# A change to a kernel

A Trainium2 kernel in Tile. Each change is traced through the code before it is run; then its result is given, and at the end why.

## The reference

~~~python
import numpy as np
def setup_inputs():
    batch, heads, seq, dim = 8, 12, 512, 64
    depth = int(np.log2(seq))
    return {
        "Q": np.random.randn(batch, heads, seq, dim).astype(np.float32),
        "K": np.random.randn(batch, heads, seq, dim).astype(np.float32),
        "V": np.random.randn(batch, heads, seq, dim).astype(np.float32),
    }
def reference(Q: np.ndarray, K: np.ndarray, V: np.ndarray) -> np.ndarray:
    batch, heads, seq, dim = Q.shape
    scale = 1.0 / np.sqrt(dim)
    mask = np.zeros((seq, seq))
    for i in range(seq):
        mask[i, i] = 1
        parent = i
        while parent > 0:
            parent = (parent - 1) // 2
            mask[i, parent] = 1
    scores = np.einsum('bhqd,bhkd->bhqk', Q, K) * scale
    scores = scores + (1 - mask) * (-1e9)
    weights = np.exp(scores - np.max(scores, axis=-1, keepdims=True))
    weights = weights / (np.sum(weights, axis=-1, keepdims=True) + 1e-10)
    return np.einsum('bhqk,bhkd->bhqd', weights, V).astype(np.float32)
import numpy as _np_drawn
_drawn = setup_inputs
def setup_inputs():
    _np_drawn.random.seed(105976188)
    return _drawn()
~~~

## The kernel

This version passes the check below.

~~~python
from contextlib import ExitStack
import numpy as np
import ml_dtypes
import concourse.bass as bass
import concourse.tile as tile
from concourse import bass_utils, mybir
from concourse._compat import with_exitstack
CODE = 2048.0
CODE_ROWS = 40
NOUT = 22
BEHIND = 48
UNITS = (
    ("A", 0), ("B", 0), ("L", 3), ("L", 1), ("A", 3), ("B", 3),
    ("T", 0), ("T", 3), ("T", 2), ("T", 1),
    ("A", 2), ("B", 2), ("L", 0), ("L", 2), ("A", 1), ("B", 1),
)
ROWS = {"T": 0, "L": 32, "A": 64, "B": 96}
TOP = 6
TILE2 = (0, 12, 10, 2)
SELF = (2, 3, 2, 3)
ORDER = (2, 0, 3, 1)
PLACE = (1, 3, 0, 2)
def _psum_unit(u):
    return 9 * (u % 2) + u // 2
def _slot_layout(t):
    found = sorted((_psum_unit(u), ROWS[kind]) for u, (kind, s) in enumerate(UNITS) if s == t)
    return [r for _, r in found], [u for u, _ in found]
def _nodes(u0):
    return np.concatenate(
        [4 * (ROWS[kind] + np.arange(32)) + t for kind, t in UNITS[u0:u0 + 4]]
    )
def _path(n):
    return [1.0 if c == "1" else -1.0 for c in bin(n + 1)[3:]]
def _mask_codes():
    k1 = np.zeros((64, 128), np.float32)
    q1 = np.zeros((64, 4, 128), np.float32)
    k2 = np.zeros((64, 128), np.float32)
    q2 = np.zeros((64, 4, 128), np.float32)
    def key(codes, row, bits, col, node):
        path = _path(node)
        assert len(path) <= bits
        codes[row:row + len(path), col] = np.array(path) * CODE
        codes[row + bits, col] = -len(path) * CODE
    def query(codes, row, bits, col, node):
        path = _path(node)[:bits]
        codes[(slice(row, row + len(path)),) + col] = path
        codes[(row + bits,) + col] = 1.0
    for c, node in enumerate(_nodes(TOP)):
        key(k1, 0, 7, c, node)
    for t in range(4):
        for c, node in enumerate(_nodes(TILE2[t])):
            key(k2, 10 * t, 9, c, node)
        for p in range(128):
            node = 4 * p + t
            query(q1, 0, 7, (PLACE[t], p), node)
            if p >= 32:
                query(q2, 10 * (SELF[t] if p < 64 else t), 9, (PLACE[t], p), node)
    return np.concatenate([k1, q1.reshape(64, -1), k2, q2.reshape(64, -1)], axis=1)
EYE = ((0, 1, 2), (2, 3, 2), (6, -2, -1), (0, 3, 2), (1, 2, 1))
def _eye_twice():
    return np.concatenate([np.eye(128, dtype=np.float32)] * 2, axis=1)
@with_exitstack
def kernel_body(
    ctx: ExitStack,
    tc: tile.TileContext,
    Q: bass.AP,
    K: bass.AP,
    V: bass.AP,
    out: bass.AP,
):
    nc = tc.nc
    B, H, S, D = Q.shape
    P = nc.NUM_PARTITIONS
    assert S == 512 and D == 64 and P == 128 and (B * H) % 4 == 0
    scale = float(1.0 / np.sqrt(D))
    NH = B * H
    NQ = NH // 4
    NP = 2 * NQ
    KB, VB = 8, 16
    assert NH % VB == 0
    fp32 = mybir.dt.float32
    bf16 = mybir.dt.bfloat16
    AF = mybir.ActivationFunctionType
    ALU = mybir.AluOpType
    Qr = Q.rearrange("b h (p t) d -> p (b h) (t d)", t=4)
    Kr = K.rearrange("b h (p t) d -> p (b h) (t d)", t=4)
    Vr = V.rearrange("b h (p t) d -> p (b h) (t d)", t=4)
    Or = out.rearrange("b h (p t) d -> p (b h) (t d)", t=4)
    perm_dram = nc.inline_tensor(_eye_twice().astype(ml_dtypes.bfloat16), name="tree_eye")
    code_dram = nc.inline_tensor(
        _mask_codes()[0:CODE_ROWS].astype(ml_dtypes.bfloat16), name="tree_codes"
    )
    ctx.enter_context(tc.manual_schedule())
    consts = ctx.enter_context(tc.tile_pool(name="consts", bufs=1))
    loads = ctx.enter_context(tc.tile_pool(name="loads", bufs=4))
    vloads = ctx.enter_context(tc.tile_pool(name="vloads", bufs=3))
    work = ctx.enter_context(tc.tile_pool(name="work", bufs=4))
    etpool = ctx.enter_context(tc.tile_pool(name="etpool", bufs=3))
    small = ctx.enter_context(tc.tile_pool(name="small", bufs=4))
    opool = ctx.enter_context(tc.tile_pool(name="opool", bufs=NOUT))
    psS = ctx.enter_context(tc.tile_pool(name="psS", bufs=1, space=bass.MemoryType.PSUM))
    psT = ctx.enter_context(tc.tile_pool(name="psT", bufs=1, space=bass.MemoryType.PSUM))
    psO = ctx.enter_context(tc.tile_pool(name="psO", bufs=1, space=bass.MemoryType.PSUM))
    ptile = consts.tile([P, 256], bf16)
    codes = consts.tile([P, 1280], bf16)
    first = {}
    for name, src in (("K", Kr), ("Q", Qr)):
        first[name] = consts.tile([P, 2, 4, D], fp32, name=f"first{name}")
    def first_load(eng, name, src):
        eng.dma_start(
            out=first[name][:, :, :, :].rearrange("p h t d -> p h (t d)"), in_=src[:, 0:2, :]
        )
    first_load(nc.sync, "K", Kr)
    nc.scalar.dma_start(out=ptile[:, :], in_=perm_dram.ap())
    first_load(nc.scalar, "Q", Qr)
    nc.sync.dma_start(out=codes[0:CODE_ROWS, :], in_=code_dram.ap())
    eye = ptile[:, 0:256]
    def eye_blocks(first, x, y):
        return bass.AP(
            eye.tensor, eye.offset + 32 * first,
            [list(eye.ap[0]), [32 * x, 2], [32 * y, 2], [1, 32]],
        )
    qperm, *perms = [eye_blocks(*e) for e in EYE]
    k1code = codes[:, 0:128]
    q1code = codes[:, 128:640]
    k2code = codes[:, 640:768]
    q2code = codes[:, 768:1280]
    idle = consts.tile([P, 512], bf16)
    nc.vector.memset(idle[:, :], 0.0)
    warm = small.tile([P, 1], fp32, name="warm")
    nc.vector.memset(warm[:, :], 0.0)
    nc.scalar.activation(out=warm[:, :], in_=warm[:, :], func=AF.Exp, scale=scale)
    nc.scalar.copy(out=codes[64:64 + CODE_ROWS, :], in_=codes[0:CODE_ROWS, :])
    NV = 2
    NE = 3
    vts, e2s = [], []
    for n in range(NE):
        e2_n = consts.tile([P, 2, 4, 128], bf16, name=f"e2_{n}")
        nc.vector.memset(e2_n[:, :, :, 0:32], 0.0)
        e2s.append(e2_n)
    for n in range(NV):
        vt_n = consts.tile([P, VB, 5, D + 2], bf16, name=f"vt{n}")
        nc.vector.memset(vt_n[:, :, :, D:D + 1], 1.0)
        vts.append(vt_n)
    qsts, ksts, vsts = {}, {}, {}
    issued = {(name, h) for name in ("kst", "qst") for h in (0, 1)}
    qTs, kTs, kqps, obs, ets, ofs = {}, {}, {}, {}, {}, {}
    def load(kept, pool, name, size, src, h0, n):
        b = h0 // size
        issued.update((name, h) for h in range(h0, h0 + n))
        if b not in kept:
            kept[b] = pool.tile([P, size, 4, D], bf16, name=name)
        return nc.gpsimd.dma_start(
            out=kept[b][:, h0 % size:h0 % size + n, :, :].rearrange("p h t d -> p h (t d)"),
            in_=src[:, h0:h0 + n, :],
        )
    def load_k(h0, n):
        return load(ksts, loads, "kst", KB, Kr, h0, n)
    def load_q(h0, n):
        return load(qsts, loads, "qst", KB, Qr, h0, n)
    def load_v(h0, n):
        return load(vsts, vloads, "vst", VB, Vr, h0, n)
    def spread(copy, o, part, h0, h1):
        vt, vst = vts[o % NV], vsts[o]
        assert all(("vst", VB * o + h) in issued for h in range(h0, h1))
        if part < 4:
            first, slot, step = ((2, 0, 3), (2, 2, -1), (1, 3, -3), (1, 1, 1))[part]
            src = vst[32:64, h0:h1, slot, :]
            src = bass.AP(
                src.tensor, src.offset, [list(src.ap[0]), list(src.ap[1]), [step * D, 2], [1, D]]
            )
            dst = vt[32 * part:32 * part + 32, h0:h1, first:first + 3:2, 0:D]
        elif part < 6:
            r = part - 4
            src = vst[64:128, h0:h1, r:3 + r:2, :]
            dst = vt[64 * r:64 * r + 64, h0:h1, 1 + r:4 + r:2, 0:D]
        else:
            j = part - 6
            src = vst[0:32, h0:h1, UNITS[TOP + j][1], :]
            dst = vt[32 * j:32 * j + 32, h0:h1, 0, 0:D]
        return copy(out=dst, in_=src)
    def spread_top(o, h0=0, h1=VB):
        for part in range(6, 10):
            spread(nc.gpsimd.tensor_copy, o, part, h0, h1)
    def transpose_one(dst, i, a, t, units, st, perm):
        step = units[1] - units[0]
        if units[2] - units[1] == step:
            dst = dst[64 * a:64 * a + 64, units[0]:units[3] + 1:step, :]
        else:
            gap = units[2] - units[0]
            dst = dst[64 * a:64 * a + 64, units[0]:units[0] + 2 * gap, :].rearrange(
                "p (x y) c -> p x y c", x=2
            )[:, :, 0:2, :]
        nc.tensor.transpose(
            out=dst, in_=st[2 * i // KB][:, 2 * i % KB + a, t, :], identity=perm
        )
    def transpose(i, halves=(0, 1)):
        if 0 in halves:
            kqps[i] = psT.tile([P, 2, 32, 32], bf16, name="kqp")
        kqp = kqps[i]
        assert all((n, 2 * i + a) in issued for n in ("kst", "qst") for a in range(2))
        for t in range(4 if 0 in halves else 0):
            for a in range(2):
                transpose_one(kqp[:, 0, :, :], i, a, t, _slot_layout(t)[1], ksts, perms[t])
        for x, t in enumerate(ORDER if 1 in halves else ()):
            for a in range(2):
                transpose_one(
                    kqp[:, 1, :, :], i, a, t, [2 * x, 2 * x + 1, 2 * x + 9, 2 * x + 10],
                    qsts, qperm,
                )
    def evac(i):
        kq = work.tile([P, 2, 16, 32], bf16, name="kq")
        kTs[i] = kq[:, 0, :, :]
        qTs[i] = kq[:, 1, :, :].rearrange("p (t u) c -> p t (u c)", t=4)
        src = kqps[i][:, :, 0:18, :]
        src = bass.AP(
            src.tensor, src.offset,
            [list(src.ap[0]), [1024, 2], [32, 8], [9 * 32, 2], [1, 32]],
        )
        nc.vector.tensor_copy(
            out=kq[:, :, :, :].rearrange("p k (x y) c -> p k x y c", y=2), in_=src
        )
    def keys(i, a, u):
        return kTs[i][64 * a:64 * a + 64, u:u + 4, :].rearrange("p u c -> p (u c)")
    def scores1(i):
        sp = psS.tile([P, 2, 512], fp32, name="s1")
        for a in range(2):
            nc.tensor.matmul(
                out=sp[:, a, :], lhsT=k1code[64 * a:64 * a + CODE_ROWS, :],
                rhs=q1code[64 * a:64 * a + CODE_ROWS, :], start=True, stop=False,
            )
        for a in range(2):
            nc.tensor.matmul(
                out=sp[:, a, :], lhsT=keys(i, a, TOP),
                rhs=qTs[i][64 * a:64 * a + 64, :, :].rearrange("p t c -> p (t c)"),
                start=False, stop=True,
            )
        et = etpool.tile([P, 2, 4, 128], bf16, name="e1")
        nc.scalar.activation(
            out=et[:, :, :, :].rearrange("p a t c -> p (a t c)"),
            in_=sp[:, :, :].rearrange("p a c -> p (a c)"),
            func=AF.Exp, scale=scale,
        )
        ets[i] = et
    def scores2(i):
        sp = psS.tile([P, 2, 4, 128], fp32, name="s2")
        flat = sp[:, :, :, :].rearrange("p a t c -> p a (t c)")
        for a in range(2):
            nc.tensor.matmul(
                out=flat[:, a, 32:512], lhsT=k2code[64 * a:64 * a + CODE_ROWS, :],
                rhs=q2code[64 * a:64 * a + CODE_ROWS, 32:512], start=True, stop=False,
            )
        for t, lo, hi in ((2, 32, 192), (0, 192, 256), (3, 288, 448), (1, 448, 512)):
            for a in range(2):
                nc.tensor.matmul(
                    out=flat[:, a, lo:hi], lhsT=keys(i, a, TILE2[t]),
                    rhs=qTs[i][64 * a:64 * a + 64, :, :].rearrange("p t c -> p (t c)")[:, lo:hi],
                    start=False, stop=t == 1,
                )
        nc.scalar.activation(
            out=e2s[i % NE][:, :, :, 32:128].rearrange("p a t c -> p (a t) c"),
            in_=sp[:, :, :, 32:128].rearrange("p a t c -> p (a t) c"),
            func=AF.Exp, scale=scale,
        )
    def values(i):
        if i < NP - 1:
            obs[i] = ob = psO.tile([P, 2, 512], fp32, name="ob")
        else:
            obs[i] = ob = psS.tile([P, 2, 512], fp32, name="s1")
        e1, e2, vt = ets[i], e2s[i % NE], vts[(2 * i // VB) % NV]
        def product(e, a, t, tile_v, lo=0, hi=128, **flags):
            nc.tensor.matmul(
                out=ob[lo:hi, a, 65 * t:65 * t + 65],
                lhsT=e[:, a, PLACE[t], lo:hi],
                rhs=vt[:, 2 * i % VB + a, tile_v, 0:D + 1],
                **flags,
            )
        def halves(a):
            for t in (0, 1):
                product(e2, a, t, 1 + SELF[t], 0, 64, start=False, stop=t == 1)
                product(e2, a, t, 1 + t, 64, 128, start=False, stop=t == 1)
        for a in range(2):
            for t in range(4):
                product(e1, a, t, 0, start=t == 0, stop=False)
            for t in (2, 3):
                product(e2, a, t, 1 + t, start=False, stop=False)
            if i == NP - 1:
                halves(a)
        if i < NP - 1:
            for a in range(2):
                halves(a)
    def norm(i):
        q, r = divmod(i, 2)
        if r == 0:
            ofs[q] = opool.tile([P, 4, 4, D], fp32, name="of")
        o4 = obs[i][:, :, 0:260].rearrange("p a (t c) -> p a t c", c=D + 1)
        rec = small.tile([P, 2, 4, 1], fp32, name="rec")
        for a, n in ((0, 2),) if i < NP - 1 else ((0, 1), (1, 1)):
            nc.vector.reciprocal(out=rec[:, a:a + n, :, :], in_=o4[:, a:a + n, :, D:D + 1])
            nc.vector.tensor_tensor(
                out=ofs[q][:, 2 * r + a:2 * r + a + n, :, :],
                in0=o4[:, a:a + n, :, 0:D],
                in1=rec[:, a:a + n, :, :].to_broadcast([P, n, 4, D]),
                op=ALU.mult,
            )
    def store(eng, q, h0=0, n=4):
        return eng.dma_start(
            out=Or[:, 4 * q + h0:4 * q + h0 + n, :],
            in_=ofs[q][:, h0:h0 + n, :, :].rearrange("p h t d -> p h (t d)"),
        )
    def pool_program():
        ops = [
            (load_k, 2, 2), (load_q, 2, 2), (load_v, 0, 8), (load_k, 4, 4),
            (load_q, 4, 2), (load_q, 6, 2), (load_k, 8, 4), (load_k, 12, 2),
            (load_q, 8, 4), (load_v, 8, 8), (load_k, 14, 2), (load_q, 12, 4),
            (load_q, 16, 8), (load_v, 16, 2), (load_k, 16, 4), (load_v, 18, 2),
            (load_v, 20, 4), (load_v, 24, 8), (load_k, 20, 4), (load_q, 24, 8),
            (load_k, 24, 8), (load_v, 32, 4), (load_v, 36, 4), (load_k, 32, 2),
            (load_v, 40, 8), (load_k, 34, 2), (load_k, 36, 4), (load_q, 32, 8),
        ]
        loaded, stored = 48, 0
        for h in range(40, NH, KB):
            ops += [(load_k, h, KB), (load_q, h, KB)]
            while loaded < min(h + 24, NH):
                ops.append((load_v, loaded, KB))
                loaded += KB
            if True and h % VB == KB:
                ops.append((spread_top, h // VB))
            while 4 * stored + 4 + BEHIND <= h + KB:
                ops.append((store, nc.gpsimd, stored))
                stored += 1
        ops += [(store, nc.gpsimd, q) for q in range(stored, NQ - 1)]
        return ops
    def ready(op, i):
        f, args = op[0], op[1:]
        if f in (load_k, load_q):
            return 2 * (i + 3) >= args[0] + args[1] - 4 * KB
        if f is load_v:
            return 2 * i >= args[0] + args[1] - 3 * VB
        if f is spread_top:
            return 2 * i >= VB * (args[0] + 1 - NV)
        return 2 * i >= 4 * (args[1] + 1)
    BY_VECTOR = {
        0: [(0, 0, 0, 8), (0, 7, 0, 8), (0, 2, 0, 8), (0, 6, 0, 8), (0, 9, 0, 4), (0, 3, 0, 8), (0, 8, 4, 8)],
        1: [(0, 4, 4, 8)],
        2: [(0, 1, 4, 8), (0, 4, 8, 16)],
        3: [(0, 5, 8, 16)],
        4: [(0, 7, 8, 16), (0, 3, 8, 16), (0, 0, 8, 16)],
        6: [(1, 1, 0, 8), (1, 7, 0, 8)],
        7: [(1, 5, 0, 16)],
        8: [(1, 6, 0, 16), (1, 9, 0, 8), (1, 0, 0, 8), (1, 9, 8, 16), (1, 8, 0, 8), (1, 3, 0, 8)],
        9: [(1, 1, 8, 12), (1, 3, 8, 16), (1, 8, 8, 16)],
        10: [(1, 1, 12, 16)],
        11: [(1, 0, 8, 16), (1, 4, 8, 16)],
        13: [(2, 2, 0, 16)],
        14: [(2, 3, 0, 16), (2, 1, 0, 8), (2, 0, 0, 16)],
        15: [(2, 4, 0, 16), (2, 5, 0, 16)],
        17: [(2, 1, 12, 16)],
    }
    BY_SCALAR = {
        0: [(0, 8, 0, 4), (0, 1, 0, 4), (0, 4, 0, 4), (0, 5, 0, 8)],
        2: [(0, 9, 4, 8)],
        3: [(0, 1, 8, 12), (0, 9, 8, 16)],
        4: [(0, 8, 8, 16), (0, 2, 8, 16), (0, 6, 8, 12)],
        5: [(0, 6, 12, 16)],
        6: [(0, 1, 12, 16)],
        7: [(1, 4, 0, 8), (1, 2, 0, 8)],
        10: [(1, 2, 8, 16)],
        12: [(1, 7, 8, 16)],
        13: [(2, 1, 8, 12)],
    }
    STEADY_VECTOR = {2: [(0, 0, 16)], 3: [(1, 0, 16)], 4: [(2, 0, 16)], 5: [(3, 0, 16)], 6: [(4, 0, 16)], 7: [(5, 0, 16)]}
    STEADY_SCALAR = {}
    def spread_by(copy, table, steady, i):
        o, j = divmod(i, 8)
        todo = table.get(i, [])
        if 3 <= o + 1 < NH // VB:
            todo = todo + [(o + 1,) + piece for piece in steady.get(j, [])]
        for args in todo:
            spread(copy, *args)
    program = pool_program()
    def pool(i):
        while program and ready(program[0], i):
            op = program.pop(0)
            op[0](*op[1:])
    def spin(name, n):
        pool, shape = (psS, [P, 2, 512]) if name == "s1" else (psO, [P, 2, 512])
        tile = pool.tile(shape, fp32, name=name)
        for _ in range(n):
            nc.tensor.matmul(
                out=tile[:, 0, :], lhsT=idle[:, 0:128], rhs=idle[:, :], start=True, stop=True
            )
    spin("s1", 9)
    for kept, name, src in ((ksts, "kst", "K"), (qsts, "qst", "Q")):
        kept[0] = loads.tile([P, KB, 4, D], bf16, name=name)
        nc.vector.tensor_copy(out=kept[0][:, 0:2, :, :], in_=first[src][:, :, :, :])
    FIRST = ['XKSQ', 'SKXQDVAT', 'SVAKQ', 'STV', 'SKQV', 'STVD', 'SVT', 'SVKQ', 'SVDKQX']
    pool(-1)
    transpose(0)
    evac(0)
    done, valued = 1, False
    for i in range(NP + 1):
        steps = FIRST[i] if i < len(FIRST) else "SVT"
        for step in steps:
            if step == "S" and i < NP:
                scores1(i)
                scores2(i)
            if step == "V" and i >= 1:
                values(i - 1)
                norm(i - 1)
                valued = True
            if step == "T" and done < NP:
                transpose(done)
                evac(done)
                done += 1
            if step == "K":
                transpose(done, (0,))
            if step == "Q":
                transpose(done, (1,))
                evac(done)
                done += 1
            if step == "X":
                spin("s1" if valued else "ob", 2)
            if step == "D":
                spread_by(nc.vector.tensor_copy, BY_VECTOR, STEADY_VECTOR, i)
            if step == "A":
                spread_by(nc.scalar.copy, BY_SCALAR, STEADY_SCALAR, i)
        if "D" not in steps:
            spread_by(nc.vector.tensor_copy, BY_VECTOR, STEADY_VECTOR, i)
        if "A" not in steps:
            spread_by(nc.scalar.copy, BY_SCALAR, STEADY_SCALAR, i)
        pool(i)
        if i == NP - 1:
            store(nc.sync, NQ - 1, 0, 2)
    assert not program
    store(nc.sync, NQ - 1, 2, 1)
    store(nc.scalar, NQ - 1, 3, 1)
_INS = ['Q', 'K', 'V']
_OUTS = [((8, 12, 512, 64), 'float32')]
def kernel(**inputs):
    import numpy as _np
    import concourse.bacc as _bacc
    import concourse.tile as _tile
    from concourse import mybir as _mybir
    from concourse.bass_utils import run_bass_kernel_spmd as _run
    nc = _bacc.Bacc("TRN2", target_bir_lowering=False, num_devices=1)
    arrays, args = {}, []
    for name in _INS:
        a = _np.ascontiguousarray(inputs[name])
        if a.dtype.kind in "iu":
            a = a.astype(_np.int64)
        arrays[f"in_{name}_dram"] = a
        args.append(nc.dram_tensor(f"in_{name}_dram", a.shape, _mybir.dt.from_np(a.dtype), kind="ExternalInput").ap())
    for i, (shape, dtype) in enumerate(_OUTS):
        dt = _mybir.dt.from_np(_np.dtype(dtype))
        args.append(nc.dram_tensor(f"out_{i}_dram", shape, dt, kind="ExternalOutput").ap())
    with _tile.TileContext(nc) as tc:
        kernel_body(tc, *args)
    r = _run(nc, [arrays], core_ids=[0])
    got = tuple(r.results[0][f"out_{i}_dram"] for i in range(len(_OUTS)))
    return got[0]
~~~

## The check

Each version is built for the chip and then run in the instruction-level simulator with its race detector on. The run must end, and the outputs must be finite and agree with the reference within bounds. A version can fail by a data race, a semaphore race, a deadlock, NaN or inf, wrong values, a read of memory that it has not written, or a refusal by the build. The simulator fills memory that was never written with NaN and refuses most reads of bytes that still belong to an earlier tile. Tile gives a tile its slot at its first write; tiles of one tag take their slots in the order in which the code first writes them, while other ready work may be reordered; a deadlock over slots is found when the kernel is built.

## Change 1, to the kernel above

~~~diff
--- before.py
+++ after.py
@@ -7,8 +7,9 @@
 from concourse._compat import with_exitstack
 CODE = 2048.0
 CODE_ROWS = 40
-NOUT = 22
-BEHIND = 48
+NOUT = 10
+BEHIND = 64
+COARSE = range(4, 12)
 UNITS = (
     ("A", 0), ("B", 0), ("L", 3), ("L", 1), ("A", 3), ("B", 3),
     ("T", 0), ("T", 3), ("T", 2), ("T", 1),
@@ -77,6 +78,7 @@
     NQ = NH // 4
     NP = 2 * NQ
     KB, VB = 8, 16
+    GP = KB // 2
     assert NH % VB == 0
     fp32 = mybir.dt.float32
     bf16 = mybir.dt.bfloat16
@@ -85,6 +87,7 @@
     Qr = Q.rearrange("b h (p t) d -> p (b h) (t d)", t=4)
     Kr = K.rearrange("b h (p t) d -> p (b h) (t d)", t=4)
     Vr = V.rearrange("b h (p t) d -> p (b h) (t d)", t=4)
+    Qc = Q.rearrange("b h (p s) d -> (b h p) (s d)", s=16)
     Or = out.rearrange("b h (p t) d -> p (b h) (t d)", t=4)
     perm_dram = nc.inline_tensor(_eye_twice().astype(ml_dtypes.bfloat16), name="tree_eye")
     code_dram = nc.inline_tensor(
@@ -94,15 +97,17 @@
     consts = ctx.enter_context(tc.tile_pool(name="consts", bufs=1))
     loads = ctx.enter_context(tc.tile_pool(name="loads", bufs=4))
     vloads = ctx.enter_context(tc.tile_pool(name="vloads", bufs=3))
-    work = ctx.enter_context(tc.tile_pool(name="work", bufs=4))
+    work = ctx.enter_context(tc.tile_pool(name="work", bufs=2))
     etpool = ctx.enter_context(tc.tile_pool(name="etpool", bufs=3))
     small = ctx.enter_context(tc.tile_pool(name="small", bufs=4))
     opool = ctx.enter_context(tc.tile_pool(name="opool", bufs=NOUT))
+    olast = ctx.enter_context(tc.tile_pool(name="olast", bufs=GP))
     psS = ctx.enter_context(tc.tile_pool(name="psS", bufs=1, space=bass.MemoryType.PSUM))
     psT = ctx.enter_context(tc.tile_pool(name="psT", bufs=1, space=bass.MemoryType.PSUM))
     psO = ctx.enter_context(tc.tile_pool(name="psO", bufs=1, space=bass.MemoryType.PSUM))
     ptile = consts.tile([P, 256], bf16)
     codes = consts.tile([P, 1280], bf16)
+    qcoarse = consts.tile([P, 2, 4, 4, 32], bf16)
     first = {}
     for name, src in (("K", Kr), ("Q", Qr)):
         first[name] = consts.tile([P, 2, 4, D], fp32, name=f"first{name}")
@@ -142,6 +147,13 @@
         vt_n = consts.tile([P, VB, 5, D + 2], bf16, name=f"vt{n}")
         nc.vector.memset(vt_n[:, :, :, D:D + 1], 1.0)
         vts.append(vt_n)
+    def head(i, a):
+        g, x = divmod(i, GP)
+        return KB * g + GP * a + x if g in COARSE else 2 * i + a
+    def code_order(rows):
+        for n, code in enumerate((q1code, q2code)):
+            src = code[rows:rows + CODE_ROWS, :].rearrange("r (t p x) -> r x t p", t=4, x=4)
+            nc.gpsimd.tensor_copy(out=qcoarse[rows:rows + CODE_ROWS, n, :, :, :], in_=src)
     qsts, ksts, vsts = {}, {}, {}
     issued = {(name, h) for name in ("kst", "qst") for h in (0, 1)}
     qTs, kTs, kqps, obs, ets, ofs = {}, {}, {}, {}, {}, {}
@@ -157,7 +169,16 @@
     def load_k(h0, n):
         return load(ksts, loads, "kst", KB, Kr, h0, n)
     def load_q(h0, n):
-        return load(qsts, loads, "qst", KB, Qr, h0, n)
+        if h0 // KB not in COARSE:
+            return load(qsts, loads, "qst", KB, Qr, h0, n)
+        assert n == KB
+        g = h0 // KB
+        issued.update(("qst", h) for h in range(h0, h0 + n))
+        qsts[g] = loads.tile([P, 2, 16, D], bf16, name="qst")
+        return nc.gpsimd.dma_start(
+            out=qsts[g][:, :, :, :].rearrange("p g s d -> p g (s d)"),
+            in_=Qc[32 * h0:32 * (h0 + n), :].rearrange("(g r) c -> r g c", g=2),
+        )
     def load_v(h0, n):
         return load(vsts, vloads, "vst", VB, Vr, h0, n)
     def spread(copy, o, part, h0, h1):
@@ -182,7 +203,7 @@
     def spread_top(o, h0=0, h1=VB):
         for part in range(6, 10):
             spread(nc.gpsimd.tensor_copy, o, part, h0, h1)
-    def transpose_one(dst, i, a, t, units, st, perm):
+    def transpose_one(dst, a, units, src, perm):
         step = units[1] - units[0]
         if units[2] - units[1] == step:
             dst = dst[64 * a:64 * a + 64, units[0]:units[3] + 1:step, :]
@@ -191,77 +212,119 @@
             dst = dst[64 * a:64 * a + 64, units[0]:units[0] + 2 * gap, :].rearrange(
                 "p (x y) c -> p x y c", x=2
             )[:, :, 0:2, :]
-        nc.tensor.transpose(
-            out=dst, in_=st[2 * i // KB][:, 2 * i % KB + a, t, :], identity=perm
-        )
+        nc.tensor.transpose(out=dst, in_=src, identity=perm)
     def transpose(i, halves=(0, 1)):
+        g, x = divmod(i, GP)
+        coarse = g in COARSE
         if 0 in halves:
             kqps[i] = psT.tile([P, 2, 32, 32], bf16, name="kqp")
         kqp = kqps[i]
-        assert all((n, 2 * i + a) in issued for n in ("kst", "qst") for a in range(2))
+        assert all(("kst", head(i, a)) in issued for a in range(2))
+        assert all(("qst", h) in issued for h in (range(KB * g, KB * g + KB) if coarse else (2 * i, 2 * i + 1)))
         for t in range(4 if 0 in halves else 0):
             for a in range(2):
-                transpose_one(kqp[:, 0, :, :], i, a, t, _slot_layout(t)[1], ksts, perms[t])
-        for x, t in enumerate(ORDER if 1 in halves else ()):
+                transpose_one(
+                    kqp[:, 0, :, :], a, _slot_layout(t)[1], ksts[g][:, head(i, a) % KB, t, :], perms[t]
+                )
+        for y, t in enumerate(ORDER if 1 in halves else ()):
             for a in range(2):
-                transpose_one(
-                    kqp[:, 1, :, :], i, a, t, [2 * x, 2 * x + 1, 2 * x + 9, 2 * x + 10],
-                    qsts, qperm,
-                )
+                if coarse:
+                    transpose_one(
+                        kqp[:, 1, :, :], a, [y // 2 + 9 * (y % 2) + 2 * h for h in range(4)],
+                        qsts[g][:, a, 4 * x + t, :], eye[:, 0:128],
+                    )
+                else:
+                    transpose_one(
+                        kqp[:, 1, :, :], a, [2 * y, 2 * y + 1, 2 * y + 9, 2 * y + 10],
+                        qsts[g][:, 2 * i % KB + a, t, :], qperm,
+                    )
+    kqgs = {}
     def evac(i):
-        kq = work.tile([P, 2, 16, 32], bf16, name="kq")
-        kTs[i] = kq[:, 0, :, :]
-        qTs[i] = kq[:, 1, :, :].rearrange("p (t u) c -> p t (u c)", t=4)
+        g, x = divmod(i, GP)
+        if x == 0:
+            kqgs[g] = work.tile([P, GP, 2, 16, 32], bf16, name="kq")
         src = kqps[i][:, :, 0:18, :]
         src = bass.AP(
             src.tensor, src.offset,
             [list(src.ap[0]), [1024, 2], [32, 8], [9 * 32, 2], [1, 32]],
         )
         nc.vector.tensor_copy(
-            out=kq[:, :, :, :].rearrange("p k (x y) c -> p k x y c", y=2), in_=src
+            out=kqgs[g][:, x, :, :, :].rearrange("p k (x y) c -> p k x y c", y=2), in_=src
         )
     def keys(i, a, u):
-        return kTs[i][64 * a:64 * a + 64, u:u + 4, :].rearrange("p u c -> p (u c)")
+        g, x = divmod(i, GP)
+        return kqgs[g][64 * a:64 * a + 64, x, 0, u:u + 4, :].rearrange("p u c -> p (u c)")
+    def columns(g, whole, lo, hi):
+        whole = whole.rearrange("p (x c) -> p x c", x=4)
+        if g in COARSE:
+            return whole[:, :, lo // 4:hi // 4]
+        return whole.rearrange("p x c -> p (x c)")[:, lo:hi]
+    def queries(i, a, lo, hi):
+        g, x = divmod(i, GP)
+        rows = slice(64 * a, 64 * a + 64)
+        if g in COARSE:
+            return kqgs[g][rows, :, 1, 4 * x:4 * x + 4, :].rearrange("p x t c -> p x (t c)")[
+                :, :, lo // 4:hi // 4
+            ]
+        return kqgs[g][rows, x, 1, :, :].rearrange("p u c -> p (u c)")[:, lo:hi]
+    def query_codes(i, a, n, lo, hi):
+        g = i // GP
+        rows = slice(64 * a, 64 * a + CODE_ROWS)
+        if g in COARSE:
+            whole = qcoarse[rows, n, :, :, :].rearrange("p x t c -> p (x t c)")
+        else:
+            whole = (q1code, q2code)[n][rows, :]
+        return columns(g, whole, lo, hi)
     def scores1(i):
+        g = i // GP
         sp = psS.tile([P, 2, 512], fp32, name="s1")
         for a in range(2):
             nc.tensor.matmul(
-                out=sp[:, a, :], lhsT=k1code[64 * a:64 * a + CODE_ROWS, :],
-                rhs=q1code[64 * a:64 * a + CODE_ROWS, :], start=True, stop=False,
+                out=columns(g, sp[:, a, :], 0, 512), lhsT=k1code[64 * a:64 * a + CODE_ROWS, :],
+                rhs=query_codes(i, a, 0, 0, 512), start=True, stop=False,
             )
         for a in range(2):
             nc.tensor.matmul(
-                out=sp[:, a, :], lhsT=keys(i, a, TOP),
-                rhs=qTs[i][64 * a:64 * a + 64, :, :].rearrange("p t c -> p (t c)"),
-                start=False, stop=True,
+                out=columns(g, sp[:, a, :], 0, 512), lhsT=keys(i, a, TOP),
+                rhs=queries(i, a, 0, 512), start=False, stop=True,
             )
         et = etpool.tile([P, 2, 4, 128], bf16, name="e1")
-        nc.scalar.activation(
-            out=et[:, :, :, :].rearrange("p a t c -> p (a t c)"),
-            in_=sp[:, :, :].rearrange("p a c -> p (a c)"),
-            func=AF.Exp, scale=scale,
-        )
+        if g in COARSE:
+            dst = et[:, :, :, :].rearrange("p a t (c x) -> p a (t c) x", x=4)
+            src = sp[:, :, :].rearrange("p a (x c) -> p a c x", x=4)
+        else:
+            dst = et[:, :, :, :].rearrange("p a t c -> p (a t c)")
+            src = sp[:, :, :].rearrange("p a c -> p (a c)")
+        nc.scalar.activation(out=dst, in_=src, func=AF.Exp, scale=scale)
         ets[i] = et
     def scores2(i):
+        g = i // GP
         sp = psS.tile([P, 2, 4, 128], fp32, name="s2")
         flat = sp[:, :, :, :].rearrange("p a t c -> p a (t c)")
         for a in range(2):
             nc.tensor.matmul(
-                out=flat[:, a, 32:512], lhsT=k2code[64 * a:64 * a + CODE_ROWS, :],
-                rhs=q2code[64 * a:64 * a + CODE_ROWS, 32:512], start=True, stop=False,
+                out=columns(g, flat[:, a, :], 32, 512), lhsT=k2code[64 * a:64 * a + CODE_ROWS, :],
+                rhs=query_codes(i, a, 1, 32, 512), start=True, stop=False,
             )
         for t, lo, hi in ((2, 32, 192), (0, 192, 256), (3, 288, 448), (1, 448, 512)):
             for a in range(2):
                 nc.tensor.matmul(
-                    out=flat[:, a, lo:hi], lhsT=keys(i, a, TILE2[t]),
-                    rhs=qTs[i][64 * a:64 * a + 64, :, :].rearrange("p t c -> p (t c)")[:, lo:hi],
-                    start=False, stop=t == 1,
+                    out=columns(g, flat[:, a, :], lo, hi), lhsT=keys(i, a, TILE2[t]),
+                    rhs=queries(i, a, lo, hi), start=False, stop=t == 1,
                 )
-        nc.scalar.activation(
-            out=e2s[i % NE][:, :, :, 32:128].rearrange("p a t c -> p (a t) c"),
-            in_=sp[:, :, :, 32:128].rearrange("p a t c -> p (a t) c"),
-            func=AF.Exp, scale=scale,
-        )
+        dst, src = e2s[i % NE][:, :, :, 32:128], sp[:, :, :, 32:128]
+        if g in COARSE:
+            src = sp[:, :, :, :].rearrange("p a x (t c) -> p a t c x", t=4)[:, :, :, 8:32, :]
+            pieces = [
+                (dst[:, a, :, :].rearrange("p t (c x) -> p t c x", x=4), src[:, a, :, :, :])
+                for a in range(2)
+            ]
+        else:
+            pieces = [
+                (dst.rearrange("p a t c -> p (a t) c"), src.rearrange("p a t c -> p (a t) c"))
+            ]
+        for dst, src in pieces:
+            nc.scalar.activation(out=dst, in_=src, func=AF.Exp, scale=scale)
     def values(i):
         if i < NP - 1:
             obs[i] = ob = psO.tile([P, 2, 512], fp32, name="ob")
@@ -272,7 +335,7 @@
             nc.tensor.matmul(
                 out=ob[lo:hi, a, 65 * t:65 * t + 65],
                 lhsT=e[:, a, PLACE[t], lo:hi],
-                rhs=vt[:, 2 * i % VB + a, tile_v, 0:D + 1],
+                rhs=vt[:, head(i, a) % VB, tile_v, 0:D + 1],
                 **flags,
             )
         def halves(a):
@@ -290,23 +353,38 @@
             for a in range(2):
                 halves(a)
     def norm(i):
-        q, r = divmod(i, 2)
-        if r == 0:
-            ofs[q] = opool.tile([P, 4, 4, D], fp32, name="of")
+        g = i // GP
+        if i >= NP - GP:
+            ofs[i] = olast.tile([P, 2, 4, D], fp32, name="ol")
+        elif i % GP == 0:
+            ofs[g] = opool.tile([P, KB, 4, D], fp32, name="of")
         o4 = obs[i][:, :, 0:260].rearrange("p a (t c) -> p a t c", c=D + 1)
         rec = small.tile([P, 2, 4, 1], fp32, name="rec")
+        first, last = head(i, 0) % KB, head(i, 1) % KB
         for a, n in ((0, 2),) if i < NP - 1 else ((0, 1), (1, 1)):
             nc.vector.reciprocal(out=rec[:, a:a + n, :, :], in_=o4[:, a:a + n, :, D:D + 1])
+            if i >= NP - GP:
+                dst = ofs[i][:, a:a + n, :, :]
+            elif n == 2:
+                dst = ofs[g][:, first:last + 1:last - first, :, :]
             nc.vector.tensor_tensor(
-                out=ofs[q][:, 2 * r + a:2 * r + a + n, :, :],
+                out=dst,
                 in0=o4[:, a:a + n, :, 0:D],
                 in1=rec[:, a:a + n, :, :].to_broadcast([P, n, 4, D]),
                 op=ALU.mult,
             )
     def store(eng, q, h0=0, n=4):
+        h = 4 * q + h0
         return eng.dma_start(
-            out=Or[:, 4 * q + h0:4 * q + h0 + n, :],
-            in_=ofs[q][:, h0:h0 + n, :, :].rearrange("p h t d -> p h (t d)"),
+            out=Or[:, h:h + n, :],
+            in_=ofs[h // KB][:, h % KB:h % KB + n, :, :].rearrange("p h t d -> p h (t d)"),
+        )
+    def store_pair(eng, i, a=0, n=2):
+        h0, h1 = head(i, 0), head(i, 1)
+        heads = slice(h0, h1 + 1, h1 - h0) if n == 2 else slice(head(i, a), head(i, a) + 1)
+        return eng.dma_start(
+            out=Or[:, heads, :],
+            in_=ofs[i][:, a:a + n, :, :].rearrange("p h t d -> p h (t d)"),
         )
     def pool_program():
         ops = [
@@ -315,8 +393,8 @@
             (load_q, 8, 4), (load_v, 8, 8), (load_k, 14, 2), (load_q, 12, 4),
             (load_q, 16, 8), (load_v, 16, 2), (load_k, 16, 4), (load_v, 18, 2),
             (load_v, 20, 4), (load_v, 24, 8), (load_k, 20, 4), (load_q, 24, 8),
-            (load_k, 24, 8), (load_v, 32, 4), (load_v, 36, 4), (load_k, 32, 2),
-            (load_v, 40, 8), (load_k, 34, 2), (load_k, 36, 4), (load_q, 32, 8),
+            (load_k, 24, 8), (load_v, 32, 8), (load_k, 32, 4), (code_order, 0),
+            (load_k, 36, 4), (load_q, 32, 8), (code_order, 64), (load_v, 40, 8),
         ]
         loaded, stored = 48, 0
         for h in range(40, NH, KB):
@@ -324,22 +402,27 @@
             while loaded < min(h + 24, NH):
                 ops.append((load_v, loaded, KB))
                 loaded += KB
-            if True and h % VB == KB:
+            if h % VB == KB:
                 ops.append((spread_top, h // VB))
             while 4 * stored + 4 + BEHIND <= h + KB:
                 ops.append((store, nc.gpsimd, stored))
                 stored += 1
-        ops += [(store, nc.gpsimd, q) for q in range(stored, NQ - 1)]
+        ops += [(store, nc.gpsimd, q) for q in range(stored, NQ - 2)]
+        ops += [(store_pair, nc.gpsimd, i) for i in (NP - 4, NP - 3)]
         return ops
     def ready(op, i):
         f, args = op[0], op[1:]
         if f in (load_k, load_q):
-            return 2 * (i + 3) >= args[0] + args[1] - 4 * KB
+            return 2 * done >= args[0] + args[1] - 4 * KB
+        if f is code_order:
+            return True
         if f is load_v:
             return 2 * i >= args[0] + args[1] - 3 * VB
         if f is spread_top:
             return 2 * i >= VB * (args[0] + 1 - NV)
-        return 2 * i >= 4 * (args[1] + 1)
+        if f is store_pair:
+            return i > args[1]
+        return i >= GP * (args[1] // 2 + 1)
     BY_VECTOR = {
         0: [(0, 0, 0, 8), (0, 7, 0, 8), (0, 2, 0, 8), (0, 6, 0, 8), (0, 9, 0, 4), (0, 3, 0, 8), (0, 8, 4, 8)],
         1: [(0, 4, 4, 8)],
@@ -352,9 +435,10 @@
         9: [(1, 1, 8, 12), (1, 3, 8, 16), (1, 8, 8, 16)],
         10: [(1, 1, 12, 16)],
         11: [(1, 0, 8, 16), (1, 4, 8, 16)],
-        13: [(2, 2, 0, 16)],
-        14: [(2, 3, 0, 16), (2, 1, 0, 8), (2, 0, 0, 16)],
-        15: [(2, 4, 0, 16), (2, 5, 0, 16)],
+        13: [(2, 2, 0, 8)],
+        14: [(2, 3, 0, 16), (2, 1, 0, 8)],
+        15: [(2, 0, 0, 16), (2, 4, 0, 16)],
+        16: [(2, 5, 0, 16), (2, 2, 8, 16)],
         17: [(2, 1, 12, 16)],
     }
     BY_SCALAR = {
@@ -394,13 +478,15 @@
     for kept, name, src in ((ksts, "kst", "K"), (qsts, "qst", "Q")):
         kept[0] = loads.tile([P, KB, 4, D], bf16, name=name)
         nc.vector.tensor_copy(out=kept[0][:, 0:2, :, :], in_=first[src][:, :, :, :])
+    TWICE = (12, 14)
     FIRST = ['XKSQ', 'SKXQDVAT', 'SVAKQ', 'STV', 'SKQV', 'STVD', 'SVT', 'SVKQ', 'SVDKQX']
+    done = 1
     pool(-1)
     transpose(0)
     evac(0)
-    done, valued = 1, False
+    valued = False
     for i in range(NP + 1):
-        steps = FIRST[i] if i < len(FIRST) else "SVT"
+        steps = FIRST[i] if i < len(FIRST) else "SVTT" if i in TWICE else "SVT"
         for step in steps:
             if step == "S" and i < NP:
                 scores1(i)
@@ -431,10 +517,10 @@
             spread_by(nc.scalar.copy, BY_SCALAR, STEADY_SCALAR, i)
         pool(i)
         if i == NP - 1:
-            store(nc.sync, NQ - 1, 0, 2)
+            store_pair(nc.sync, NP - 2)
     assert not program
-    store(nc.sync, NQ - 1, 2, 1)
-    store(nc.scalar, NQ - 1, 3, 1)
+    store_pair(nc.sync, NP - 1, 0, 1)
+    store_pair(nc.scalar, NP - 1, 1, 1)
 _INS = ['Q', 'K', 'V']
 _OUTS = [((8, 12, 512, 64), 'float32')]
 def kernel(**inputs):
~~~

### Trace

1. The diff, in order.
- Constants: `NOUT` 22→10, `BEHIND` 48→64, `COARSE` is groups 4..11, `GP` = 4. `Qc` is a new DRAM view with 16 rows of a head per partition row.
- Pools: `work` 4→2 buffers with a larger `kq`; new `olast`; new constant `qcoarse`.
- `head` and `code_order` are new; `load_q` has a coarse form under the tag `qst`.
- `evac`, `keys` and `queries` use the group tile `kqgs`, and `scores1` and `scores2` through the last two; `transpose`, `columns` and `query_codes` are changed or new.
- `values`, `norm`, `store` and `store_pair` use the new head numbering.
- `pool_program`, `ready`, the spread tables for octet 2, `TWICE`, and the last stores.

2. SBUF bytes per partition.
- Constants: `ptile` 512, `codes` 2560, `first` 4096, `idle` 1024, `e2` 6144, `vt` 21120, `qcoarse` 2·4·4·32·2 = 2048. Sum 37504.
- `loads` 2·4·4096 = 32768, `vloads` 24576, `work` 2·8192 = 16384, `etpool` 6144, `small` about 256.
- `opool` 10·8192 = 81920, `olast` 4·2048 = 8192.
- The total is 207744. The Trainium skill's SBUF page leaves about 208 KiB after the descriptor scratch, which is 212992. It fits by about 5 KiB.
- PSUM tiles are unchanged: `s1`, `s2`, `kqp` and `ob` take two banks each, eight in all.

3. Coarse query load. `Qc[32 * h0:32 * (h0 + n), :]` has 256 rows, split `"(g r) c -> r g c"`. Partition 32·h'+c of half a holds rows 16c..16c+15 of head 8g+4a+h'. The tile `[P, 2, 16, D]` is 4096 bytes like the other `qst` tiles and is fully written. `assert n == KB` holds for `(load_q, 32, 8)` and all later loads.

4. Does the transpose land where evac reads? Input `qsts[g][:, a, 4 * x + t, :]` gives 128 columns (h', c) of node 16c+4x+t. The destination units are y//2+9(y%2)+2h; evac maps PSUM unit 9(u%2)+u//2 to u, so u = 4h+y. The largest unit is 1+9+6 = 16, the last that evac reads. `ORDER` = (2,0,3,1) and `PLACE` = (1,3,0,2) give PLACE[ORDER[y]] = y. The step of 2 takes the first branch of `transpose_one`. Innermost runs are 32 bf16 on a 64-byte boundary, so the pairwise 2-byte writes described on the Trainium skill's PSUM page land at their own addresses. `eye[:, 0:128]` is the plain identity. Closed.

5. Column order. `queries` for head x takes `kqgs[g][rows, :, 1, 4 * x:4 * x + 4, :]`: columns (x'', place, c), node 4(4c+x'')+t. `code_order` uses `"r (t p x) -> r x t p"`, so code column p = 4c+x'' lands at (x'', t, c). They agree. Both halves, rows 0..39 and 64..103, are filled.

6. Ranges. lo//4 and hi//4 give 8..48, 48..64, 72..112 and 112..128 in each 128-wide block. The range 32..192 is place 0 with p≥32 and place 1 with p<64; 8..48 is the same set. The code matmul covers 8..128 with `start=True`, clearing the bank; the key matmuls add onto written columns. Each `a` has its own bank. Exp reads c from 8 to 32 of each t, all inside 8..128, so no unwritten PSUM is read.

7. Exp outputs. In `scores1`, dst is `"p a t (c x) -> p a (t c) x"`; t stride 128 equals 32·4, so it merges, shape [128,2,128,4]. The source is [128,2,128,4]. In `scores2` each piece is [128,4,24,4] on both sides, three free dims, and the split over `a` keeps it there. The result is in p order, which `values` expects.

8. Are all four query evacuations of a group traced before its first `S`? A coarse `queries` reads every x of the group. `done` after i: 0→2, 1→4, 2→5, 3→6, 4→7, 5→8, 6→9, 7→10, 8→11, 9→12, 10→13, 11→14, 12→16 (`SVTT`), 13→17, 14→19, 15→20. Pair 16 opens group 4 and needs 20: met exactly. From then on `done` at the start of i is i+4, so i = 4g sees 4g+4. Groups 5..11 are met exactly too.

9. `work` has two slots. Group 2 is first written by evac(8) at i=6; group 0 is last read at i=3. Group 3 by evac(12) at i=10, after group 1's i=7. Group 4 by evac(16) at i=13, after group 2's i=11. Group 5 by evac(20) at i=16, after S, while group 3 ended at i=15. Group 6 at i=20 after group 4's i=19. No slot waits on a later reader.

10. Pool queue. At pool(-1), `done` = 1 admits loads ending at head 34 or less, and V up to 46, through `(load_v, 32, 8)`. Pool(0) has done=2: k32 and `code_order(0)`. k32 takes group 0's slot, so it waits for transposes of pairs 2 and 3; their loads are earlier on the queue, so no cycle. Pool(1): k36, q32, `code_order(64)`, v40. `qcoarse` is thus complete long before i=16. `done` is bound before `pool(-1)`.

11. Later loads. k40/q40 at i=5; v56 and `spread_top(2)` at i=8; group 6 at 8; group 7 at 12; group 8 at 16; group 9 at 20; group 10 at 24; group 11 at 27. Group g is first transposed at i=4g−4 from group 5 on (16, 20, ..., 40), group 4 at i=13. Every `issued` assertion holds.

12. Spreads for octet 2. Pair 16 uses indices 0 and 4, at i=17, before that trip's spread. Indices 0..7: part 0 at 15, 1 at 14, 2 at 13, 3 at 14, 4 at 15, 5 at the end of 16, and 6..9 by `spread_top(2)` at 8. Upper halves: part 2 at 16, part 1 at 13 and 17. Does the jump in head order reach 12 too early? Pair 20 uses 8 and 12 at i=21, later than 17. `vt` slot 0 was last read by values(7) at i=8, traced before pool(8). v80 reuses octet 2's slot at i=20, after 17.

13. Outputs. `norm` writes heads x and x+4 of `ofs[g]` with step 4, or both in order for groups 0..3. Group 10 takes group 0's slot at i=41; stores 0 and 1 are traced at 20. `store` readiness i≥4(g+1) follows norm(4g+3), which runs in trip 4g+4. Stores cover q 0..21, heads 0..87. Keys 44..47 of `ofs` do not meet groups 0..10. `store_pair` 44, 45, 46 and both halves of 47 cover 88..95, each after its norm. The last program entry is ready at i=46, so `assert not program` holds.

14. Forecast: no fault found. The riskiest access is the cross-pair query read in `queries`, with zero slack at i=16; `"SVTT" if i in TWICE` brings `done` to 20 and closes it. What remains uncertain is the small SBUF margin and builder acceptance of the new operand shapes.

Verdict before the run: it passes the check (chance of passing: 88 in 100).

### Result

The version passed the check. It also gave the right result on a Trainium2 chip.

## Why change 1 passed

A near version read memory that it had not written, or went out of bounds:

~~~text
RuntimeError: Attempt to read data for sbuf tensor of_3191 (id: 161) accessed memory that's potentially conflicting with
  - of_293 (line 357, id: 33)
~~~

From that version to this one:

~~~diff
--- before.py
+++ after.py
@@ -8,5 +8,5 @@
 CODE = 2048.0
 CODE_ROWS = 40
-NOUT = 11
+NOUT = 10
 BEHIND = 64
 COARSE = range(4, 12)
@@ -102,4 +102,5 @@
     small = ctx.enter_context(tc.tile_pool(name="small", bufs=4))
     opool = ctx.enter_context(tc.tile_pool(name="opool", bufs=NOUT))
+    olast = ctx.enter_context(tc.tile_pool(name="olast", bufs=GP))
     psS = ctx.enter_context(tc.tile_pool(name="psS", bufs=1, space=bass.MemoryType.PSUM))
     psT = ctx.enter_context(tc.tile_pool(name="psT", bufs=1, space=bass.MemoryType.PSUM))
@@ -354,5 +355,7 @@
     def norm(i):
         g = i // GP
-        if i % GP == 0:
+        if i >= NP - GP:
+            ofs[i] = olast.tile([P, 2, 4, D], fp32, name="ol")
+        elif i % GP == 0:
             ofs[g] = opool.tile([P, KB, 4, D], fp32, name="of")
         o4 = obs[i][:, :, 0:260].rearrange("p a (t c) -> p a t c", c=D + 1)
@@ -361,8 +364,8 @@
         for a, n in ((0, 2),) if i < NP - 1 else ((0, 1), (1, 1)):
             nc.vector.reciprocal(out=rec[:, a:a + n, :, :], in_=o4[:, a:a + n, :, D:D + 1])
-            if n == 2:
+            if i >= NP - GP:
+                dst = ofs[i][:, a:a + n, :, :]
+            elif n == 2:
                 dst = ofs[g][:, first:last + 1:last - first, :, :]
-            else:
-                dst = ofs[g][:, first + a:first + a + 1, :, :]
             nc.vector.tensor_tensor(
                 out=dst,
@@ -380,8 +383,7 @@
         h0, h1 = head(i, 0), head(i, 1)
         heads = slice(h0, h1 + 1, h1 - h0) if n == 2 else slice(head(i, a), head(i, a) + 1)
-        rows = slice(heads.start % KB, heads.start % KB + heads.stop - heads.start, heads.step)
         return eng.dma_start(
             out=Or[:, heads, :],
-            in_=ofs[h0 // KB][:, rows, :, :].rearrange("p h t d -> p h (t d)"),
+            in_=ofs[i][:, a:a + n, :, :].rearrange("p h t d -> p h (t d)"),
         )
     def pool_program():
~~~

The place most easily broken is the last pair, i = 47, whose two heads are normalised separately. `head(47, 0)` is 91 and `head(47, 1)` is 95, so `first` is 3 and `last` is 7.

In the near version the single-head branch wrote `first + a`: rows 3 and 4. The store of head 95 read row 7, which no `norm` wrote. With `NOUT = 11`, group 11 reuses group 0's slot, so row 7 still held that tile's bytes. This fits `of_3191` conflicting with `of_293`, likely groups 11 and 0. The message does not name the access. A stepped pair read over rows not yet written is a less likely cause, not run apart.

In this version `norm` writes `dst = ofs[i][:, a:a + n, :, :]` and `store_pair` reads `ofs[i][:, a:a + n, :, :]`: the same index on both sides, in a tile of two heads. `olast` has `GP` = 4 slots for pairs 44..47, so no slot is reused. `opool` still reuses group 0's slot for group 10, but its stores follow `norm` of all eight heads.

The rule comes from the check and the message: the simulator refuses most reads of bytes still belonging to an earlier tile.

The trace in hindsight. Step 13 came nearest: it found the separate pair tiles and store coverage, yet "each after its norm" checks order only. It never compared the index that `norm(47)` writes for a = 1 with the index its store reads, the fault of the near version.

Step 11 is false in "group 6 at 8". Its first load ends at head 56, so `ready` needs 2·`done` ≥ 24, that is 12; after trip 8 `done` is 11, so it is traced at 9. Its first transpose is at 20, so nothing changes.

The result settles step 14's doubts for this version: the SBUF margin (about 5 KiB) and acceptance of the new operand shapes.

To carry over. When a change spaces paired heads apart in a staging tile, recompute the written and stored row for every branch, above all the last pair handled one head at a time.
